# A change to a kernel

A Trainium2 kernel in raw Bass. Each change is traced through the code before it is run; then its result is given, and at the end why.

## The inputs

From the reference program:

~~~python
D_MODEL = 1024
BATCH = 1
SEQ = 512
DEPTH = 2
DEC_BATCH = 1
DEC_SEQ = 64
PAST_LEN = 512
CHUNK = 64
N_MIXERS = 2
N_SSD_LAYERS = (DEPTH + 1) // 2
N_CMLP_LAYERS = DEPTH // 2
SSD_D_INNER = 2 * D_MODEL
SSD_HEAD_DIM = 64
SSD_HEADS = SSD_D_INNER // SSD_HEAD_DIM
SSD_GROUPS = 8
SSD_STATE = 128
SSD_CONV = 4
SSD_CONV_DIM = SSD_D_INNER + 2 * SSD_GROUPS * SSD_STATE
SSD_IN_DIM = SSD_D_INNER + SSD_CONV_DIM + SSD_HEADS
CM_BLOCK = 128
CM_WIDTH = 2 * D_MODEL
CM_GROUPS = 8
FFN_HIDDEN = 4 * D_MODEL
DN_ALPHA = (2 * DEPTH) ** 0.25
DN_BETA = (8 * DEPTH) ** -0.25
LN_EPS = 1e-5
kernel_name = "hybrid_ssd_chunk_gmlp_streaming_step"
_drawn_inputs = setup_inputs
def setup_inputs(seed: int = 0) -> dict:
    key = jax.random.key(seed)
    ks = jax.random.split(key, 32)
    f32 = jnp.float32
    def nrm(k, shape, scale):
        return jax.random.normal(k, shape, f32) * scale
    nS, nC = N_SSD_LAYERS, N_CMLP_LAYERS
    dt0 = jnp.exp(jax.random.uniform(ks[8], (nS, SSD_HEADS), f32, np.log(1e-3), np.log(1e-1)))
    dt_bias = dt0 + jnp.log(-jnp.expm1(-dt0))
    return {
        "x_prompt": nrm(ks[0], (BATCH, SEQ, D_MODEL), 1.0),
        "x_sample": nrm(ks[1], (DEC_BATCH, DEC_SEQ, D_MODEL), 1.0),
        "state_ssm": nrm(ks[2], (nS, DEC_BATCH, SSD_HEADS, SSD_HEAD_DIM, SSD_STATE), 0.5),
        "state_conv": nrm(ks[3], (nS, DEC_BATCH, SSD_CONV - 1, SSD_CONV_DIM), 1.0),
        "ssd_w_in": nrm(ks[4], (nS, D_MODEL, SSD_IN_DIM), D_MODEL ** -0.5),
        "ssd_conv_w": nrm(ks[5], (nS, SSD_CONV, SSD_CONV_DIM), SSD_CONV ** -0.5),
        "ssd_conv_b": nrm(ks[6], (nS, SSD_CONV_DIM), 0.02),
        "ssd_dt_bias": dt_bias,
        "ssd_a_log": jnp.log(jax.random.uniform(ks[9], (nS, SSD_HEADS), f32, 1.0, 16.0)),
        "ssd_d": 1.0 + nrm(ks[10], (nS, SSD_HEADS), 0.1),
        "ssd_norm_w": 1.0 + nrm(ks[11], (nS, SSD_D_INNER), 0.02),
        "ssd_w_out": nrm(ks[12], (nS, SSD_D_INNER, D_MODEL), SSD_D_INNER ** -0.5 * DN_BETA),
        "cm_w_in": nrm(ks[13], (nC, D_MODEL, 2 * CM_WIDTH), D_MODEL ** -0.5),
        "cm_b_in": nrm(ks[14], (nC, 2 * CM_WIDTH), 0.02),
        "cm_ln_g": 1.0 + nrm(ks[15], (nC, CM_WIDTH), 0.02),
        "cm_ln_b": nrm(ks[16], (nC, CM_WIDTH), 0.02),
        "cm_w_s": nrm(ks[17], (nC, CM_GROUPS, CM_BLOCK, CM_BLOCK), CM_BLOCK ** -0.5),
        "cm_b_s": 1.0 + nrm(ks[18], (nC, CM_GROUPS, CM_BLOCK), 0.1),
        "cm_w_out": nrm(ks[19], (nC, CM_WIDTH, D_MODEL), CM_WIDTH ** -0.5 * DN_BETA),
        "ffn_w1": nrm(ks[20], (DEPTH, D_MODEL, FFN_HIDDEN), D_MODEL ** -0.5),
        "ffn_w2": nrm(ks[21], (DEPTH, FFN_HIDDEN, D_MODEL), FFN_HIDDEN ** -0.5 * DN_BETA),
        "ln1_g": 1.0 + nrm(ks[22], (DEPTH, D_MODEL), 0.02),
        "ln1_b": nrm(ks[23], (DEPTH, D_MODEL), 0.02),
        "ln2_g": 1.0 + nrm(ks[24], (DEPTH, D_MODEL), 0.02),
        "ln2_b": nrm(ks[25], (DEPTH, D_MODEL), 0.02),
    }
def setup_inputs(seed=0):
    import zlib
    import numpy as np
    out = dict(_drawn_inputs(seed))
    spreads = {}
    factors = {'ssd_norm_w': 7.215, 'cm_ln_g': 2.752, 'cm_ln_b': 2.901}
    for name, (base, spread) in spreads.items():
        noise = np.random.default_rng([zlib.crc32(name.encode()), seed]).standard_normal(out[name].shape)
        drawn = base * np.exp(spread * noise) if base else spread * noise
        out[name] = __import__('jax').numpy.asarray(drawn.astype(out[name].dtype))
    for name, factor in factors.items():
        out[name] = (out[name] * factor).astype(out[name].dtype)
    return out
~~~

## The kernel

This version passes the check below. Parts that the changes do not touch are left out, as marked.

~~~python
from contextlib import ExitStack
import concourse.bass as bass
from concourse import mybir
F32 = mybir.dt.float32
F32R = mybir.dt.float32r
ALU = mybir.AluOpType
ACT = mybir.ActivationFunctionType
P = 128
D = 1024
KT = D // P
# ... lines 11 to 16 stand in the diff
RAW = HALO + TP + HALO + TS
CONV = RAW - HALO
GROUPS, HPG, HD, NST = 8, 4, 64, 128
HEADS = GROUPS * HPG
Q = 128
NCH = 5
ALPHA = (2 * 2) ** 0.25
# ... lines 24 to 28 left out
U_SSD = 1
U_WOUT = U_SSD + 6 * GROUPS
U_FFN0 = U_WOUT + 16
U_V = U_FFN0 + 64
U_U = U_V + 16
U_CMOUT = U_U + 16
# ... lines 35 to 38 left out
PV_BU = PV_GRP + GROUPS * 4
PV_LN = PV_BU + 16
# ... lines 41 to 46 left out
ORDER = [0, 4, 1, 2, 3]
# ... lines 48 to 50 left out
def slot_turn(u):
    return (u if u < U_V else u - 16) // 2
FFN_BLOCKS = [("up", 0), ("up", 1), ("down", 0), ("up", 2), ("down", 1), ("up", 3), ("down", 2), ("down", 3)]
class Semaphores:
    def __init__(self, sem):
# ... lines 56 to 61 left out
        self.w_ready = sem("w_ready")
        self.gemm_done = sem("gemm_done")
# ... lines 64 to 83 left out
        self.hs_out = sem("hs_out")
        self.hp_out = sem("hp_out")
# ... lines 86 to 106 left out
        self.h_ready = sem("h_ready")
# ... lines 108 to 118 left out
        self.hid_ready = sem("hid_ready")
        self.hid_hi = sem("hid_hi")
        self.hid_lo = sem("hid_lo")
        self.res_ready = sem("res_ready")
        self.stat_zero = sem("stat_zero")
        self.sum1_ready = sem("sum1_ready")
        self.sqr_ready = sem("sqr_ready")
        self.sqr_b_ready = sem("sqr_b_ready")
        self.sum2_ready = sem("sum2_ready")
        self.stat_done = sem("stat_done")
        self.msq_ready = sem("msq_ready")
        self.var_ready = sem("var_ready")
        self.var_ln = sem("var_ln")
        self.rstd_ready = sem("rstd_ready")
        self.mr_ready = sem("mr_ready")
        self.nrm_a = sem("nrm_a")
        self.nrm_b = sem("nrm_b")
        self.nrm_b_pool = sem("nrm_b_pool")
        self.nrm_x = sem("nrm_x")
# ... lines 138 to 143 stand in the diff
        self.gam_in = sem("gam_in")
        self.bet_in = sem("bet_in")
        self.ws_in = sem("ws_in")
        self.bs_in = sem("bs_in")
        self.ws_masked = sem("ws_masked")
# ... lines 149 to 168 left out
class Memory:
    def __init__(self, nc, ctx):
        base = (nc.sbuf_base + 63) // 64 * 64
        end = nc.sbuf_usable_end
        self.at = base
        def put(name, shape, dt=F32, offset=None):
            n = 4
            for s in shape[1:]:
                n *= s
            where = self.at if offset is None else (offset + 31) // 32 * 32
            assert where + n <= end, (name, where + n - end)
# ... lines 180 to 187 stand in the diff
        self.hl = put("hl", [P, 16, T], F32R)
        w0 = self.at
        self.wraw = put("wraw", [P, RING, UNIT])
        self.wl = put("wl", [P, RING, UNIT], F32R, offset=w0)
        self.wh = put("wh", [P, RING, UNIT], F32R)
        self.pv = put("pv", [P, PV_N])
        self.ident = put("ident", [P, P])
        self.ones = put("ones", [P, P])
        self.causal = put("causal", [P, P])
        self.eps = put("eps", [P, 1])
# ... lines 198 to 200 left out
        t0 = self.at
# ... lines 202 to 233 left out
        row = T * 4
        self.r = put("r", [P, KT, T], offset=t0)
        self.rl = put("rl", [P, 2, T], offset=t0 + 8 * row)
        self.hq = put("hq", [P, 2, T], offset=t0 + 10 * row)
        self.s1 = put("s1", [P, 2, HT], offset=t0 + 12 * row)
        self.s2 = put("s2", [P, 2, HT], offset=t0 + 13 * row)
        self.msq = put("msq", [P, 2, HT], offset=t0 + 14 * row)
        self.rstd = put("rstd", [P, 2, HT], offset=t0 + 15 * row)
        self.mr = put("mr", [P, 2, HT], offset=t0 + 16 * row)
# ... lines 243 to 248 stand in the diff
        vrow = NTOK * P * 4
        self.v1 = put("v1", [P, 8, NTOK, P], offset=g0)
        self.v2 = put("v2", [P, 2, 16 * T], offset=h0)
        self.bb = put("bb", [P, CMW], offset=l0)
        g0 += 8 * vrow
        self.vm = put("vm", [P, 2, NTOK, P], offset=g0)
        g0 += 2 * vrow
        self.wsm = put("wsm", [P, BLK], offset=g0)
# ... lines 257 to 270 left out
        self.ps = ctx.enter_context(nc.psum_tensor("ps", [P, 8, 512], F32))
        self.acum_dram = nc.dram_tensor("acum_scratch", [HEADS, T], F32).ap()
        self.sem = S = Semaphores(lambda name: ctx.enter_context(nc.semaphore(name)))
        self.w_in = [S.w_in0, S.w_in1, S.w_in2, S.w_in3]
        self.slot_evac = [S.slot_evac0, S.slot_evac1]
        self.x_in = [S.x_in0, S.x_in1, S.x_in2, S.x_in3]
        self.vrow_out = [S.vrow_out0, S.vrow_out1]
def wait(engine, sem, value):
    if not isinstance(value, int) or value > 0:
        engine.wait_ge(sem, value)
def one(t, i):
    if isinstance(i, int):
        return t[:, i]
    v = t[:, bass.ds(i, 1)]
    if len(v.shape) == 3:
        return v.rearrange("p a t -> p (a t)")
    if len(v.shape) == 4:
# ... lines 288 to 294 stand in the diff
    return (h == 1 or k >= 4) if n == 3 else (h == 1 and k % 2 == 0)
# ... lines 296 to 316 stand in the diff
def state_out(m, n):
    if n == 1:
        return m.ps[:, 5, :].rearrange("p (h a) -> p h a", a=2 * HD)[:, :, HD:]
    return m.ps[:, 7, 0:HPG * HD].rearrange("p (h d) -> p h d", d=HD)
def halves(ap):
    return ap.rearrange("p (h t) -> p h t", h=2)
def bank_pair(m, s):
    return m.ps[:, 2 * s:2 * s + 2, 0:HT]
# ... lines 325 to 328 left out
def sync_program(sp, m, A):
    S = m.sem
# ... lines 331 to 337 left out
    def load(u, s):
        sp.wait_ge(S.gemm_done, u - 3)
# ... lines 340 to 345 left out
    for h in range(2):
        for k in range(0, KT, 2):
            wait_affine(sp, m, 3, h, k)
            wait_affine(sp, m, 3, h, k + 1)
            sp.dma_start(A["y"][:, k:k + 2, h * HT:(h + 1) * HT], m.r[:, k:k + 2, h * HT:(h + 1) * HT]).then_inc(S.y_out, 16)
# ... lines 351 to 354 left out
    sp.wait_ge(S.hs_out, 16 * GROUPS)
    sp.wait_ge(S.hp_out, 16 * GROUPS)
    sp.wait_ge(S.acum_out, 16)
def pool_program(pool, m, A):
    S = m.sem
    def split(u, s, arrived):
        pool.wait_ge(m.w_in[s], arrived)
        pool.tensor_tensor(m.tick[:, 1:2], m.tick[:, 0:1], m.tick[:, 0:1], ALU.add)
        pool.tensor_scalar(m.wh[:, s], m.wraw[:, s], 1.0, 1.0, ALU.mult, ALU.mult).then_inc(S.w_hi, 1)
        pool.wait_ge(S.w_hi, u + 1)
        pool.tensor_tensor(m.wl[:, s], m.wraw[:, s], m.wh[:, s], ALU.subtract).then_inc(S.w_ready, 1)
    def split_one(u):
        split(u, u % RING, 16 * (u // RING + 1))
    def run(u0, n):
        with pool.Fori(0, n) as i:
            for j in range(RING):
                u = u0 + j
                split(4 * i + u, u % RING, 16 * i + 16 * (u // RING + 1))
    def square_b6(n, u0):
        u = u0 + 6
        pool.wait_ge(m.slot_evac[u % 2], slot_turn(u) + 1)
        pool.wait_ge(S.sum2_ready, 10 * n + 5)
        r = half_of(m.r, 6, 1)
        pool.tensor_tensor(half_of(m.sqm, 0, 1), r, r, ALU.mult).then_inc(S.sqr_b_ready, 1)
    def x_lo(n, h, k):
        wait_affine(pool, m, n, h, k)
        pool.tensor_tensor(half_of(m.xl, k, h), m.xf[:, k % 4], half_of(m.xh, k, h), ALU.subtract
                           ).then_inc(S.x_lo_pool, 1)
    def norm(n, u0):
        split_one(u0)
# ... lines 385 to 398 stand in the diff
    pool.memset(m.causal[:, :], 1.0).then_inc(S.consts, 1)
    pool.memset(m.ones[:, :], 1.0).then_inc(S.consts, 1)
    pool.memset(m.eps[:, :], EPS).then_inc(S.consts, 1)
    pool.memset(m.tokd[:, NCH - 1, :], 0.0).then_inc(S.tokd_zero, 1)
# ... lines 403 to 407 left out
    pool.wait_ge(S.w_ready, 1)
    run(1, (U_FFN0 - 1) // RING)
    norm(0, U_FFN0)
    run(U_FFN0 + 4, (U_V - U_FFN0) // RING - 1)
    norm(1, U_V)
    run(U_V + 4, 1)
    pool.wait_ge(S.ws_in, 16)
    pool.affine_select(out=m.wst[:, :, :], in_=m.wst[:, :, :], compare_op=ALU.is_ge, fill=0.0, base=0,
                       pattern=[[0, 8], [1, BLK]], channel_multiplier=-1).then_inc(S.ws_masked, 1)
    run(U_V + 8, (U_FFN1 - U_V) // RING - 2)
    norm(2, U_FFN1)
# ... lines 419 to 427 stand in the diff
    mm = pe.matmul
    def products(out, w, k, x, start, stop):
        w_hi, w_lo = m.wh[:, w, k * P:(k + 1) * P], m.wl[:, w, k * P:(k + 1) * P]
# ... lines 431 to 437 stand in the diff
        steps = [(h, k) for h in range(2) for k in range(KT)] if each is None else \
            [(h, k) for k in range(KT) for h in range(2)]
# ... lines 440 to 454 stand in the diff
        pe.wait_ge(S.sum2_ready, 10 * n + 8 + 2 * h)
        mm(m.ps[:, 6 + h, 0:HT], m.ones[:, :], m.s2[:, h], start=True, stop=True).then_inc(S.stat_done, 1)
    def last_block(n, u0, xh, xl):
        run_few(u0, 6, xh, xl)
        for h in range(2):
            for u in (u0 + 6, u0 + 7):
                s = u % 2
                if h == 0:
# ... lines 463 to 488 stand in the diff
    pe.wait_ge(S.consts, 6)
    for c in range(NCH):
        n = TS if c == 4 else Q
        last = pe.transpose(m.ps[0:n, 4 + c // 4, (c % 4) * P:(c % 4) * P + P],
                            m.dtt[:, DT_OUT, c * Q:c * Q + n], m.ident[:, :])
    last.then_inc(S.tok_t, 1)
    run_few(6, 1, m.xh, m.xl)
    def chunk_in(g, n):
        t0, q = cols(n)
# ... lines 498 to 506 left out
        for j, tile in enumerate((0, 2, 3)):
            last = pe.transpose(b[0:q, (j + 1) * P:(j + 2) * P], m.act[:, tile, t0:t0 + q], m.ident[:, :])
        last.then_inc(S.s1_done, 1)
    def chunk_out(g, n):
        t0, q = cols(n)
# ... lines 512 to 524 left out
        for j in range(2):
            for p in range(2):
                e = 2 * j + p
                last = mm(yb[p * HD:(p + 1) * HD, j * Q:j * Q + q], m.xdt[0:q, k, e * HD:(e + 1) * HD],
                          m.dec[0:q, k, e, 0:q], start=True, stop=True)
            if n > 0:
                last = mm(yb[:, (2 + j) * Q:(2 + j) * Q + q], h[:, j * P:(j + 1) * P], m.act[:, 1, t0:t0 + q],
                          start=True, stop=True)
        last.then_inc(S.s_done, 1)
    def mean_squares(g):
        pe.wait_ge(S.sq_sum, g + 1)
        for h in range(2):
            last = mm(m.ps[:, 6 + h, 0:HT], m.ones[:, :], m.y[:, 0, h * HT:(h + 1) * HT], start=True, stop=True)
        last.then_inc(S.ms_done, 1)
    def group(g, even, first=False, last=False):
# ... lines 540 to 565 left out
    group(0, True, first=True)
    with pe.Fori(0, (GROUPS - 2) // 2) as i:
        group(2 * i + 1, False)
        group(2 * i + 2, True)
    pe.wait_ge(S.yn_lo, GROUPS // 2)
    group(GROUPS - 1, False, last=True)
    run_few(U_WOUT + 6, 2, m.hh[:, 0:8], m.hl[:, 0:8])
    pe.wait_ge(S.yn_lo, GROUPS)
# ... lines 574 to 582 stand in the diff
                pe.wait_ge(S.hid_lo, 32 * layer + 8 * (c + 1))
                if c == 3:
                    last_block(n + 1, u0 + 8 * b, m.hh[:, k:k + 8], m.hl[:, k:k + 8])
# ... lines 586 to 592 stand in the diff
        s, k = (U_V + kp) % RING, 2 * kp + kk
        out = m.ps[0:n, V_BANK[t], :]
        x_hi, x_lo = m.xh[:, k, t * P:t * P + n], m.xl[:, k, t * P:t * P + n]
        w_hi, w_lo = m.wh[:, s, kk * 512:kk * 512 + 512], m.wl[:, s, kk * 512:kk * 512 + 512]
        mm(out, x_hi, w_hi, start=(k == 0), stop=False)
        mm(out, x_hi, w_lo, start=False, stop=False)
        return mm(out, x_lo, w_hi, start=False, stop=(k == KT - 1))
    def v_first():
        layer_norm_sums(1, 1)
        for tiles_of in ((0, 1), (2, 3, 4)):
            h = 0 if tiles_of[0] == 0 else 1
            for k in range(KT):
                wait_x(pe, m, 1, h, k)
                pe.wait_ge(S.w_ready, U_V + k // 2 + 1)
                for t in tiles_of:
                    last = v_products(t, k // 2, k % 2)
                    if t == 4 and k % 2:
                        last.then_inc(S.gemm_done, 1)
                    elif t < 4 and k == KT - 1:
                        last.then_inc(S.v_done, 1)
    def v_block(b):
        for kp in range(4):
            pe.wait_ge(S.w_ready, 4 * b + (U_V + kp + 1))
            for t in range(NTOK):
                if kp == 0:
                    pe.wait_ge(S.v_gelu, 5 * b + (t - 4))
                for kk in range(2):
                    last = v_products(t, kp, kk)
                if kp == 3 and t < 4:
                    last.then_inc(S.v_done, 1)
            last.then_inc(S.gemm_done, 1)
# ... lines 624 to 643 left out
def scalar_program(act, m, A):
    S = m.sem
    f = act.activation
    act.dma_start(m.pv[:, :], A["pv"]).then_inc(S.pv_in, 16)
    act.dma_start(m.chalo[:, :, :, :], A["conv_halo"]).then_inc(S.chalo_in, 16)
    act.wait_ge(m.w_in[0], 16)
    f(m.wh[:, 0], m.wraw[:, 0], ACT.Copy).then_inc(S.w_hi, 1)
    for k in range(KT):
        act.wait_ge(m.x_in[k // 2], 16)
        f(m.xh[:, k], m.xr[:, k], ACT.Copy).then_inc(S.x_hi, 1)
# ... lines 654 to 692 left out
    def exp_acum(g):
        act.wait_ge(S.acb_in, 16 * g + 16)
        wait(act, S.h_ready, 5 * g)
        for p in range(2):
            at = slice(p * HD, (p + 1) * HD)
# ... lines 698 to 713 left out
    def round_y(g):
        at = slice(2 * g, 2 * g + 2) if isinstance(g, int) else bass.ds(2 * g, 2)
        act.wait_ge(S.yn_f, 2 * g + 2)
        f(m.hh[:, at], m.gy[:, :, :], ACT.Copy).then_inc(S.yn_hi, 1)
    act.wait_ge(S.x_lo, KT)
# ... lines 719 to 731 left out
    def group(g, more, first=False):
# ... lines 733 to 750 left out
        act.dma_start(dst, m.hsn[:, :]).then_inc(S.hs_out, 16)
# ... lines 752 to 756 left out
        act.dma_start(dst, m.hp[:, :]).then_inc(S.hp_out, 16)
        act.wait_ge(S.gate_ready, g + 1)
        f(m.y[:, :, :], m.gy[:, :, :], ACT.Square).then_inc(S.sq_ready, 1)
# ... lines 760 to 763 left out
    group(0, True, first=True)
    with act.Fori(1, GROUPS - 1) as g:
        group(g, True)
    group(GROUPS - 1, False)
    rms(GROUPS - 1)
    round_y(GROUPS - 1)
    act.wait_ge(S.ctail_ready, 2 * 4 * GROUPS)
    act.dma_start(A["conv_tail"], m.ctail[:, :, :, :, :]).then_inc(S.tail_out, 16)
    def square(n, idx):
        wait(act, S.sum2_ready, 10 * n + (idx - 1))
        j = idx % 2
# ... lines 775 to 780 stand in the diff
            act.wait_ge(m.slot_evac[(u0 + k) % 2], slot_turn(u0 + k) + 1)
            square(n, k)
        def square_half(j):
            act.wait_ge(S.res_half, 2 * n + j + 1)
            square(n, 6 + j)
        def square_b7():
            u = u0 + 7
# ... lines 788 to 800 stand in the diff
                return
            wait_centred(act, m, n, h, k)
            gain, bias = gain_and_bias(m, n, k)
            na = m.na[:, k % 4]
            if n == 3:
                f(half_of(m.r, k, h), na, ACT.Identity, bias=bias, scale=gain).then_inc(S.nrm_x, 1)
                return
            last = f(half_of(m.xh, k, h), na, ACT.Identity, bias=bias, scale=gain)
            if affine_by_act(n, h, k):
                wait_xf_slot(act, m, n, h, k)
                last = f(m.xf[:, k % 4], na, ACT.Identity, bias=bias, scale=gain)
            last.then_inc(S.nrm_x, 1)
# ... lines 813 to 840 left out
        for k in range(KT):
            tile(1, k)
    def ffn(layer, u0):
        for b, (kind, c) in enumerate(FFN_BLOCKS):
            if kind == "up":
                with act.Fori(0, 4) as i:
                    for j in range(2):
# ... lines 848 to 860 stand in the diff
        act.dma_start(m.bb[:, :], A["bias_v"].to_broadcast([P, CMW])).then_inc(S.bb_in, 16)
    layer_norm(1, U_V - 8, load_v_bias)
    wait_x(act, m, 1, 1, 6)
    wait_x(act, m, 1, 1, 7)
# ... lines 865 to 870 left out
    for part, place in ((0, "v1"), (1, "v2")):
        with act.Fori(0, 2) as i:
            for t in range(NTOK):
# ... lines 874 to 880 left out
                f(dst, m.ps[0:n, V_BANK[t], :].rearrange("p (m c) -> p m c", c=P), ACT.Gelu_apprx_tanh).then_inc(S.v_gelu, 1)
    act.wait_ge(S.v_mv, NTOK)
    f(m.vrs[:, :, :], m.vmv[:, :, 1:2], ACT.Ln, bias=m.eps[:, :]).then_inc(S.v_ln, 1)
    act.wait_ge(S.v_ln, 1)
    f(m.vrs[:, :, :], m.vrs[:, :, :], ACT.Exp, scale=-0.5).then_inc(S.v_rs, 1)
    def u_tile(i, j):
# ... lines 887 to 890 left out
        act.wait_ge(S.gemm_done, 2 * i + (u + 1))
        wait(act, S.uv_ready, 2 * i + (j - 1))
        bias = m.pv[:, bass.ds(2 * i + (PV_BU + j), 1)] if not isinstance(i, int) else m.pv[:, PV_BU + j:PV_BU + j + 1]
        f(halves(m.ug[:, j]), bank_pair(m, u % 2), ACT.Gelu_apprx_tanh, bias=bias).then_inc(m.slot_evac[u % 2], 1)
        act.wait_ge(S.uv_ready, 2 * i + (j + 1))
        f(one(m.hh, 2 * i + j), m.sb[:, j], ACT.Copy).then_inc(S.uv_hi, 1)
    u_tile(0, 0)
    u_tile(0, 1)
# ... lines 899 to 905 stand in the diff
    S = m.sem
    tt, ts, stt, cp = dve.tensor_tensor, dve.tensor_scalar, dve.scalar_tensor_tensor, dve.tensor_copy
    dve.wait_ge(S.w_hi, 1)
    tt(m.wl[:, 0], m.wraw[:, 0], m.wh[:, 0], ALU.subtract).then_inc(S.w_ready, 1)
    for k in range(KT):
        dve.wait_ge(S.x_hi, k + 1)
        tt(m.xl[:, k], m.xr[:, k], m.xh[:, k], ALU.subtract).then_inc(S.x_lo, 1)
    dve.wait_ge(S.x_lo, KT)
# ... lines 914 to 917 left out
    ts(m.nega[:, :], m.nega[:, :], -1.0, None, ALU.mult).then_inc(S.dt_dve, 1)
    dve.wait_ge(S.gemm_done, 1)
    ts(halves(d[:, 0]), bank_pair(m, 0), m.pv[:, PV_DTB:PV_DTB + 1], None, ALU.add).then_inc(m.slot_evac[0], 1)
    dve.wait_ge(S.dt_act, 3)
    ts(d[:, 3], d[:, 2], 1.0, None, ALU.add).then_inc(S.dt_dve, 1)
    dve.wait_ge(S.dt_dve, 2)
    ts(d[:, 5], d[:, 3], 1.0, None, ALU.subtract).then_inc(S.dt_dve, 1)
    dve.reciprocal(d[:, 6], d[:, 3]).then_inc(S.dt_dve, 1)
    dve.wait_ge(S.dt_dve, 4)
    tt(d[:, 5], d[:, 2], d[:, 5], ALU.subtract).then_inc(S.dt_dve, 1)
    dve.wait_ge(S.dt_dve, 5)
    tt(d[:, 5], d[:, 5], d[:, 6], ALU.mult).then_inc(S.dt_dve, 1)
    dve.wait_ge(S.dt_dve, 6)
    dve.wait_ge(S.dt_act, 4)
    stt(d[:, 1], d[:, 0], 0.0, d[:, 5], ALU.max, ALU.add).then_inc(S.dt_dve, 1)
    dve.wait_ge(S.dt_dve, 7)
    tt(d[:, 1], d[:, 1], d[:, 4], ALU.add).then_inc(S.dt_dve, 1)
    dve.wait_ge(S.dt_dve, 8)
    ts(d[:, 2], d[:, 1], m.nega[:, :], None, ALU.mult).then_inc(S.dt_dve, 1)
    dve.wait_ge(S.dt_dve, 9)
    dve.wait_ge(S.consts, 6)
    for c in range(NCH):
        q = TS if c == 4 else Q
        dve.tensor_tensor_scan(d[:, DT_OUT, c * Q:c * Q + q], m.ones[:, 0:q], d[:, 2, c * Q:c * Q + q],
                               0.0, ALU.mult, ALU.add).then_inc(S.dt_dve, 1)
# ... lines 943 to 949 left out
    def conv(g, j):
# ... lines 951 to 953 left out
        turn = slot_turn(u)
        dve.wait_ge(m.slot_evac[s], 3 * g + (turn + 1))
        dve.wait_ge(S.cpar_ready, g + 1)
        for b, at in enumerate((TP, RAW - HALO)):
            dst = m.ctail[:, g, j, b] if isinstance(g, int) else \
                m.ctail[:, bass.ds(g, 1), j, b].rearrange("p a c -> p (a c)")
            cp(dst, r[:, at:at + HALO]).then_inc(S.ctail_ready, 1)
# ... lines 961 to 963 left out
        ts(a, r[:, 0:CONV], m.cpar[:, j, 0:1], m.cpar[:, j, 4:5], ALU.mult, ALU.add).then_inc(S.conv_tap, 1)
# ... lines 965 to 967 left out
    def group_columns(g):
        dve.wait_ge(S.tokd_ready, 2)
        for dst, at in ((m.gdt, 0), (m.gac, HEADS)):
# ... lines 971 to 976 left out
        last = m.acb[:, :, 0:TP].rearrange("p h (c q) -> p c h q", q=Q)[:, :, :, Q - 1]
# ... lines 978 to 1002 left out
    def before(g, n):
        t0, q = cols(n)
# ... lines 1005 to 1011 left out
        for e in range(HPG):
            last = ts(m.dec[0:q, k, e, 0:q], m.acb[0:q, e, t0:t0 + q], m.gac[0:q, ORDER[n], e:e + 1], 0.0,
                      ALU.subtract, ALU.min)
        last.then_inc(S.dec_arg, 1)
    def operands(g, n):
        t0, q = cols(n)
# ... lines 1018 to 1033 left out
    def after(g, n):
        t0, q = cols(n)
# ... lines 1036 to 1054 left out
        for j in range(2):
            last = stt(m.y[:, j, t0:t0 + q], m.act[:, 2 + j, t0:t0 + q], m.skip[:, j:j + 1], yb[:, j * Q:j * Q + q],
# ... lines 1057 to 1079 left out
    def scale(g):
# ... lines 1081 to 1084 left out
    def split(g):
        at = slice(2 * g, 2 * g + 2) if isinstance(g, int) else bass.ds(2 * g, 2)
        dve.wait_ge(S.yn_hi, g + 1)
        tt(m.hl[:, at], m.gy[:, :, :], m.hh[:, at], ALU.subtract).then_inc(S.yn_lo, 1)
    def residual_first(u0, i, j, k=None):
# ... lines 1090 to 1096 left out
        stt(one(m.r, k), one(m.xl, k).bitcast(F32), ALPHA, one(m.r, k), ALU.mult, ALU.add
            ).then_inc(S.res_ready, 1)
    def group(g, more, first=False):
# ... lines 1100 to 1143 left out
    group(0, True, first=True)
# ... lines 1145 to 1147 left out
    def residual_add(u0, i, j, k=None):
        u = u0 + j
        s = u % 2
        r = halves(one(m.r, 2 * i + j if k is None else k))
        dve.wait_ge(S.gemm_done, 2 * i + (u + 1))
        dve.wait_ge(m.slot_evac[1 - s], i + (slot_turn(u - 1) + 1))
        tt(r, bank_pair(m, s), r, ALU.add).then_inc(m.slot_evac[s], 1)
    def block(u0, kind, n=0):
        if kind == "first":
            with dve.Fori(0, 4) as i:
# ... lines 1158 to 1164 stand in the diff
    def sums(n, idx, j, s1, s2, tile, sq):
        wait(dve, S.sum1_ready, 10 * n + idx)
        tt(s1, s1, tile, ALU.add).then_inc(S.sum1_ready, 1)
        if idx == 8:
            dve.wait_ge(S.sqr_b_ready, n + 1)
        else:
# ... lines 1171 to 1178 stand in the diff
        for k in range(6):
            u = u0 + k
# ... lines 1181 to 1186 stand in the diff
            dve.wait_ge(S.half_done, 2 * n + j + 1)
            tt(r, m.ps[:, 2 * s, 0:HT], r, ALU.add).then_inc(S.res_half, 1)
            dve.wait_ge(S.res_half, 2 * n + j + 1)
            sums(n, 6 + j, j, m.s1[:, 0], m.s2[:, 0], r, half_of(m.sqm, j, 0))
        def add_b(j):
            u = u0 + 6 + j
            r = half_of(m.r, 6 + j, 1)
            dve.wait_ge(S.gemm_done, u + 1)
            tt(r, m.ps[:, 2 * (u % 2) + 1, 0:HT], r, ALU.add).then_inc(m.slot_evac[u % 2], 1)
        def sums_b(j):
            u = u0 + 6 + j
# ... lines 1198 to 1211 stand in the diff
            wait_centred(dve, m, n, h, k)
            gain, bias = gain_and_bias(m, n, k)
            if n < 3:
                wait_xf_slot(dve, m, n, h, k)
            ts(m.xf[:, k % 4] if n < 3 else half_of(m.r, k, h), m.na[:, k % 4], gain, bias, ALU.mult, ALU.add).then_inc(S.nrm_f, 1)
# ... lines 1217 to 1223 stand in the diff
                    affine(h, k - 2)
# ... lines 1225 to 1231 stand in the diff
                    tt(na[:, 0], na[:, 0], m.mr[:, h], ALU.subtract).then_inc(S.nrm_b, 1)
                if k == 0 and after_first is not None:
# ... lines 1234 to 1239 stand in the diff
        add_b(0)
        sums_b(0)
        scaled_mean(0)
        add_b(1)
        if n < 3:
            tiles_normed(0, after_first=lambda: sums_b(1), before_second=lambda: variance(1))
        else:
            sums_b(1)
# ... lines 1248 to 1250 left out
    def ffn(layer, u0):
        for b, (kind, c) in enumerate(FFN_BLOCKS):
            if kind == "up":
                with dve.Fori(0, 4) as i:
# ... lines 1255 to 1271 stand in the diff
    ffn(0, U_FFN0)
    wait_x(dve, m, 1, 1, 6)
    wait_x(dve, m, 1, 1, 7)
    dve.memset(m.v1[TS:P, :, 4, :], 0.0).then_inc(S.v_zero, 1)
    dve.wait_ge(S.gemm_done, U_V)
    v2 = m.v2[TS:P, :, 8 * T:8 * T + 4 * NTOK * P].rearrange("p a (m t c) -> p a m t c", t=NTOK, c=P)
# ... lines 1278 to 1281 left out
    def v_bias(b, t):
# ... lines 1283 to 1285 left out
        else:
            dve.wait_ge(S.gemm_done, 4 * b + (U_V + 4))
        bank = m.ps[0:n, V_BANK[t], :]
        row = m.bb[0:n, bass.ds(512 * b, 512)] if not isinstance(b, int) else m.bb[0:n, 512 * b:512 * (b + 1)]
        tt(bank, bank, row, ALU.add).then_inc(S.v_bias, 1)
# ... lines 1291 to 1307 left out
    def norm_v(k, kv, j):
# ... lines 1309 to 1314 left out
        cut = (lambda x: x[:, k * P:(k + 1) * P]) if isinstance(k, int) else (lambda x: x[:, bass.ds(P * k, P)])
        dve.wait_ge(S.vm_n, k + 1)
        tt(m.vm[:, j], m.vm[:, j], repeat(cut(m.gam), NTOK), ALU.mult).then_inc(S.vm_g, 1)
        dve.wait_ge(S.vm_g, k + 1)
        tt(m.vm[:, j], m.vm[:, j], repeat(cut(m.bet), NTOK), ALU.add).then_inc(S.vm_ready, 1)
# ... lines 1320 to 1322 left out
    def mix(i, j):
        row = m.bsb[:, bass.ds(i, 1), :].rearrange("p a c -> p (a c)") if not isinstance(i, int) else m.bsb[:, i, :]
        u = U_U + j
        dve.wait_ge(S.mix_done, 2 * i + (j + 1))
        tt(m.sb[:, j, 0:TP].rearrange("p (n t) -> p n t", t=BLK),
           m.ps[:, 4 + 2 * j, :].rearrange("p (n t) -> p n t", t=BLK), repeat(row, 4), ALU.add).then_inc(S.s_bias, 1)
        tt(m.sb[:, j, TP:T], m.ps[:, 5 + 2 * j, 0:TS], row[:, 0:TS], ALU.add).then_inc(S.s_bias, 1)
        dve.wait_ge(S.s_bias, 4 * i + (2 * j + 2))
        dve.wait_ge(m.slot_evac[u % 2], i + (slot_turn(u) + 1))
        tt(m.sb[:, j], m.sb[:, j], m.ug[:, j], ALU.mult).then_inc(S.uv_ready, 1)
# ... lines 1333 to 1364 left out
    S = m.sem
# ... lines 1366 to 1374 left out
def encoder_program(nc, A):
    with ExitStack() as ctx:
        m = Memory(nc, ctx)
        A = dict(A, acum=m.acum_dram)
        block = ctx.enter_context(nc.Block())
# ... lines 1380 to 1399 left out
def kernel(x_prompt, x_sample, state_ssm, state_conv, ssd_w_in, ssd_conv_w, ssd_conv_b, ssd_dt_bias, ssd_a_log, ssd_d,
# ... lines 1401 to 1432 left out
    pv = f(np.concatenate([
# ... lines 1434 to 1470 left out
~~~

## The check

Each version is built for the chip and then run in the instruction-level simulator with its race detector on. The run must end, and the outputs must be finite and agree with the reference within bounds. A version can fail by a data race, a semaphore race, a deadlock, NaN or inf, wrong values, a read of memory that it has not written, or a refusal by the build. The simulator fills memory that was never written with NaN and refuses most reads of bytes that still belong to an earlier tile.

## Change 1, to the kernel above

~~~diff
--- before.py
+++ after.py
@@ -11,6 +11,7 @@
 TP, TS = 512, 64
 T = TP + TS
 HT = T // 2
+TX = T + 2
 UNIT = 1024
 RING = 4
 HALO = 3
@@ -138,6 +139,24 @@
         self.nrm_f = sem("nrm_f")
         self.half_done = sem("half_done")
         self.res_half = sem("res_half")
+        self.ext_hi = sem("ext_hi")
+        self.ext_lo = sem("ext_lo")
+        self.xt_hi = sem("xt_hi")
+        self.xt_lo = sem("xt_lo")
+        self.d_sums = sem("d_sums")
+        self.d_msq = sem("d_msq")
+        self.d_mean = sem("d_mean")
+        self.d_var = sem("d_var")
+        self.d_ln = sem("d_ln")
+        self.d_rstd = sem("d_rstd")
+        self.d_mr = sem("d_mr")
+        self.gain_ready = sem("gain_ready")
+        self.cd_ready = sem("cd_ready")
+        self.t_ready = sem("t_ready")
+        self.rl_ready = sem("rl_ready")
+        self.rn_scaled = sem("rn_scaled")
+        self.rn_centred = sem("rn_centred")
+        self.rn_ready = sem("rn_ready")
         self.x_lo_pool = sem("x_lo_pool")
         self.y_out = sem("y_out")
         self.bb_in = sem("bb_in")
@@ -180,8 +199,10 @@
             if offset is None:
                 self.at += (n + 31) // 32 * 32
             return nc.alloc_sbuf_tensor_at(name, shape, dt, offset=where)
-        self.xh = put("xh", [P, KT, T], F32R)
-        self.xl = put("xl", [P, KT, T], F32R)
+        self.xh_ext = put("xh", [P, KT, TX], F32R)
+        self.xl_ext = put("xl", [P, KT, TX], F32R)
+        self.xh = self.xh_ext[:, :, 0:T]
+        self.xl = self.xl_ext[:, :, 0:T]
         h0 = self.at
         self.hh = put("hh", [P, 16, T], F32R)
         l0 = self.at
@@ -243,6 +264,10 @@
         self.na = put("na", [P, 4, HT], offset=t0 + 17 * row)
         self.xf = put("xf", [P, 4, HT], offset=t0 + 19 * row)
         self.sqm = put("sqm", [P, 2, T], offset=t0 + 21 * row)
+        self.ta = put("ta", [P, 2, T], offset=t0 + 23 * row)
+        self.mean = put("mean", [P, 2, HT], offset=t0 + 25 * row)
+        self.again = put("again", [P, 2, 2 * KT], offset=t0 + 26 * row)
+        self.cd = put("cd", [P, 2, 2], offset=t0 + 26 * row + 128)
         self.gam = put("gam", [P, CMW], offset=t0)
         self.bet = put("bet", [P, CMW], offset=t0 + CMW * 4)
         g0 = t0 + 8 * row
@@ -288,7 +313,7 @@
         return v.rearrange("p a b t -> p (a b) t")
     return v.rearrange("p a b c t -> p (a b) c t")
 def wait_x(engine, m, n, h, k):
-    engine.wait_ge(m.sem.x_lo_pool, 16 * n + 8 * h + k + 1)
+    engine.wait_ge(m.sem.x_lo_pool, 16 * (n // 2) + 8 * h + k + 1)
 def half_of(t, k, h):
     return t[:, k, h * HT:(h + 1) * HT]
 def affine_by_act(n, h, k):
@@ -296,21 +321,29 @@
 def wait_affine(engine, m, n, h, k):
     by_act = affine_by_act(n, h, k)
     if n < 3:
-        engine.wait_ge(m.sem.nrm_x, 16 * n + 8 * h + k + 1)
+        engine.wait_ge(m.sem.nrm_x, 8 * h + k + 1)
     elif by_act:
-        engine.wait_ge(m.sem.nrm_x, 16 * 3 + 8 * h + k - 3)
+        engine.wait_ge(m.sem.nrm_x, 16 + 8 * h + k - 3)
     if not by_act:
-        engine.wait_ge(m.sem.nrm_f, 12 * n + (k + 1 if h == 0 else 8 + (k + 1) // 2))
+        engine.wait_ge(m.sem.nrm_f, 12 * (n // 2) + (k + 1 if h == 0 else 8 + (k + 1) // 2))
 def wait_centred(engine, m, n, h, k):
     if n < 3 or k % 2 == 0:
-        engine.wait_ge(m.sem.nrm_b, 8 * n + 4 * h + k // 2 + 1)
+        engine.wait_ge(m.sem.nrm_b, 8 * (n // 2) + 4 * h + k // 2 + 1)
     else:
         engine.wait_ge(m.sem.nrm_b_pool, 4 * h + (k + 1) // 2)
 def wait_xf_slot(engine, m, n, h, k):
-    if (n, h) != (0, 0) or k >= 4:
+    if (n, h) != (1, 0) or k >= 4:
         wait_x(engine, m, *four_before(n, h, k))
 def four_before(n, h, k):
-    return (n, h, k - 4) if k >= 4 else (n, 0, k + 4) if h else (n - 1, 1, k + 4)
+    return (n, h, k - 4) if k >= 4 else (n, 0, k + 4) if h else (n - 2, 1, k + 4)
+def ext_half(t, k, h):
+    return t[:, k, 0:HT] if h == 0 else t[:, k, HT:TX]
+def pv_pair(m, n):
+    at = PV_LN + 16 * n
+    return m.pv[:, at:at + KT], m.pv[:, at + KT:at + 2 * KT]
+def gain_bias_columns(m, n):
+    at = PV_LN + 16 * n
+    return m.pv[:, at:at + 2 * KT].rearrange("p (j k) -> p k j", j=2)
 def gain_and_bias(m, n, k):
     at = PV_LN + 16 * n + k
     return m.pv[:, at:at + 1], m.pv[:, at + 8:at + 9]
@@ -385,14 +418,15 @@
         split_one(u0 + 1)
         square_b6(n, u0 - 8)
         split_one(u0 + 2)
+        if n != 1:
+            split_one(u0 + 3)
+            return
         for k in range(KT):
-            if n == 1 and k == 4:
+            if k == 4:
                 split_one(u0 + 3)
             x_lo(n, 0, k)
         for k in range(KT):
             x_lo(n, 1, k)
-        if n != 1:
-            split_one(u0 + 3)
     pool.memset(m.tick[:, :], 0.0).then_inc(S.tick_zero, 1)
     pool.wait_ge(S.tick_zero, 1)
     pool.memset(m.ident[:, :], 0.0).then_inc(S.consts, 1)
@@ -419,9 +453,9 @@
     run(U_FFN1 + 4, (UNITS - U_FFN1) // RING - 1)
     square_b6(3, UNITS - 8)
     for h in range(2):
-        pool.wait_ge(S.mr_ready, 2 * 3 + h + 1)
+        pool.wait_ge(S.mr_ready, 2 + h + 1)
         for k in range(1, KT, 2):
-            pool.wait_ge(S.nrm_a, 8 * 3 + 4 * h + k // 2 + 1)
+            pool.wait_ge(S.nrm_a, 8 + 4 * h + k // 2 + 1)
             pool.tensor_tensor(m.na[:, k % 4], m.na[:, k % 4], m.mr[:, h], ALU.subtract).then_inc(S.nrm_b_pool, 1)
 def tensor_program(pe, m, A):
     S = m.sem
@@ -431,7 +465,7 @@
         mm(out, w_hi, x[0], start=start, stop=False)
         mm(out, w_hi, x[1], start=False, stop=False)
         return mm(out, w_lo, x[0], start=False, stop=stop)
-    def unit(u, w, turn, xh, xl, each=None):
+    def unit(u, w, turn, xh, xl, each=None, half=half_of):
         s = w % 2
         pe.wait_ge(S.w_ready, u + 1)
         wait(pe, m.slot_evac[s], turn)
@@ -440,15 +474,23 @@
         for h, k in steps:
             if each is not None and h == 0:
                 each(k)
-            last = products(m.ps[:, 2 * s + h, 0:HT], w, k, (half_of(xh, k, h), half_of(xl, k, h)), k == 0, k == KT - 1)
+            x = half(xh, k, h), half(xl, k, h)
+            last = products(m.ps[:, 2 * s + h, 0:x[0].shape[-1]], w, k, x, k == 0, k == KT - 1)
         last.then_inc(S.gemm_done, 1)
-    def run_few(u0, n, xh, xl):
+    def run_few(u0, n, xh, xl, half=half_of):
         for u in range(u0, u0 + n):
-            unit(u, u % RING, slot_turn(u), xh, xl)
-    def run(u0, n, xh, xl):
+            unit(u, u % RING, slot_turn(u), xh, xl, half=half)
+    def run(u0, n, xh, xl, half=half_of):
         with pe.Fori(0, n) as i:
             for j in range(RING):
-                unit(4 * i + (u0 + j), (u0 + j) % RING, 2 * i + slot_turn(u0 + j), xh, xl)
+                unit(4 * i + (u0 + j), (u0 + j) % RING, 2 * i + slot_turn(u0 + j), xh, xl, half=half)
+    def deferred_sums(n):
+        for h in range(2):
+            pe.wait_ge(S.sum1_ready, 10 * n + 8 + 2 * h)
+            mm(m.ps[:, 4 + h, 0:HT], m.ones[:, :], m.s1[:, h], start=True, stop=True)
+            pe.wait_ge(S.sum2_ready, 10 * n + 8 + 2 * h)
+            last = mm(m.ps[:, 6 + h, 0:HT], m.ones[:, :], m.s2[:, h], start=True, stop=True)
+        last.then_inc(S.d_sums, 1)
     def layer_norm_sums(n, h):
         pe.wait_ge(S.sum1_ready, 10 * n + 8 + 2 * h)
         mm(m.ps[:, 4 + h, 0:HT], m.ones[:, :], m.s1[:, h], start=True, stop=True)
@@ -463,26 +505,25 @@
                     pe.wait_ge(S.w_ready, u + 1)
                     pe.wait_ge(m.slot_evac[s], slot_turn(u))
                 for k in range(KT):
-                    if (h, u, k) == (1, u0 + 6, 6):
+                    if n % 2 and (h, u, k) == (1, u0 + 6, 6):
                         layer_norm_sums(n, 0)
                     last = products(m.ps[:, 2 * s + h, 0:HT], u % RING, k, (half_of(xh, k, h), half_of(xl, k, h)),
                                     k == 0, k == KT - 1)
                 last.then_inc(S.gemm_done if h else S.half_done, 1)
-    def first_pair(n, u0):
-        layer_norm_sums(n, 1)
+    def first_unit(n, u):
+        s = u % 2
         for h in range(2):
+            pe.wait_ge(S.xt_lo, 5 * n + 8 + 2 * h)
+            if h == 0:
+                pe.wait_ge(S.w_ready, u + 1)
+                pe.wait_ge(m.slot_evac[s], slot_turn(u))
+            else:
+                deferred_sums(n)
+                pe.wait_ge(S.ext_lo, n // 2 + 1)
             for k in range(KT):
-                wait_x(pe, m, n, h, k)
-                for u in (u0, u0 + 1):
-                    s = u % 2
-                    if k == 0:
-                        pe.wait_ge(S.w_ready, u + 1)
-                        if h == 1:
-                            pe.wait_ge(m.slot_evac[s], slot_turn(u))
-                    last = products(m.ps[:, 2 * s + h, 0:HT], u % RING, k, (half_of(m.xh, k, h), half_of(m.xl, k, h)),
-                                    k == 0, k == KT - 1)
-                    if h == 1 and k == KT - 1:
-                        last.then_inc(S.gemm_done, 1)
+                x = ext_half(m.xh_ext, k, h), ext_half(m.xl_ext, k, h)
+                last = products(m.ps[:, 2 * s + h, 0:x[0].shape[-1]], u % RING, k, x, k == 0, k == KT - 1)
+        last.then_inc(S.gemm_done, 1)
     unit(0, 0, 0, m.xh, m.xl, each=lambda k: pe.wait_ge(S.x_lo, k + 1))
     run_few(1, 5, m.xh, m.xl)
     pe.wait_ge(S.dt_dve, DT_STEPS)
@@ -574,9 +615,9 @@
     last_block(0, U_WOUT + 8, m.hh[:, 8:16], m.hl[:, 8:16])
     def ffn(layer, u0):
         n = 2 * layer
-        first_pair(n, u0)
-        run_few(u0 + 2, 2, m.xh, m.xl)
-        run(u0 + 4, 3, m.xh, m.xl)
+        first_unit(n, u0)
+        run_few(u0 + 1, 3, m.xh_ext, m.xl_ext, ext_half)
+        run(u0 + 4, 3, m.xh_ext, m.xl_ext, ext_half)
         for b, (kind, c) in enumerate(FFN_BLOCKS):
             k = 8 * (c % 2)
             if kind == "down":
@@ -586,7 +627,7 @@
                 else:
                     run(u0 + 8 * b, 2, m.hh[:, k:k + 8], m.hl[:, k:k + 8])
             elif b > 1:
-                run(u0 + 8 * b, 2, m.xh, m.xl)
+                run(u0 + 8 * b, 2, m.xh_ext, m.xl_ext, ext_half)
     ffn(0, U_FFN0)
     def v_products(t, kp, kk):
         n = TS if t == 4 else P
@@ -775,6 +816,33 @@
         out, src = (m.sqm[:, j], m.r[:, idx]) if idx < 6 else \
             (half_of(m.sqm, j, 0), half_of(m.r, idx, 0))
         f(out, src, ACT.Square).then_inc(S.sqr_ready, 1)
+    def layer_norm_deferred(n, u0):
+        d = n // 2
+        gain, bias = pv_pair(m, n)
+        act.wait_ge(S.res_ready, 8 * (d + 1))
+        f(m.xh_ext[:, :, T:TX], gain_bias_columns(m, n), ACT.Copy).then_inc(S.ext_hi, 1)
+        def round_scaled(k, h=None):
+            cut = (lambda t: t[:, k]) if h is None else (lambda t: half_of(t, k, h))
+            f(cut(m.xh), cut(m.r), ACT.Identity, scale=gain[:, k:k + 1]).then_inc(S.xt_hi, 1)
+        for k in range(6):
+            act.wait_ge(m.slot_evac[(u0 + k) % 2], slot_turn(u0 + k) + 1)
+            square(n, k)
+            round_scaled(k)
+        for j in range(2):
+            act.wait_ge(S.res_half, 2 * n + j + 1)
+            square(n, 6 + j)
+            round_scaled(6 + j, 0)
+        for j in range(2):
+            act.wait_ge(m.slot_evac[(u0 + 6 + j) % 2], slot_turn(u0 + 6 + j) + 1)
+            round_scaled(6 + j, 1)
+        f(half_of(m.sqm, 1, 1), half_of(m.r, 7, 1), ACT.Square).then_inc(S.sqr_ready, 1)
+        act.wait_ge(S.d_sums, d + 1)
+        f(m.msq[:, :, :], m.ps[:, 4:6, 0:HT], ACT.Square, scale=1.0 / D).then_inc(S.d_msq, 1)
+        f(m.mean[:, :, :], m.ps[:, 4:6, 0:HT], ACT.Copy, scale=1.0 / D).then_inc(S.d_mean, 1)
+        act.wait_ge(S.d_var, 2 * d + 2)
+        f(m.msq[:, :, :], m.msq[:, :, :], ACT.Ln, bias=m.eps[:, :]).then_inc(S.d_ln, 1)
+        act.wait_ge(S.d_ln, d + 1)
+        f(m.rstd[:, :, :], m.msq[:, :, :], ACT.Exp, scale=-0.5).then_inc(S.d_rstd, 1)
     def layer_norm(n, u0, between=None):
         act.wait_ge(S.stat_zero, 2 * n + 2)
         for k in range(6):
@@ -788,13 +856,13 @@
             act.wait_ge(m.slot_evac[u % 2], slot_turn(u) + 1)
             f(half_of(m.sqm, 1, 1), half_of(m.r, 7, 1), ACT.Square).then_inc(S.sqr_ready, 1)
         def mean_squared(h):
-            act.wait_ge(S.stat_done, 2 * n + h + 1)
+            act.wait_ge(S.stat_done, 2 * (n // 2) + h + 1)
             f(m.msq[:, h], m.ps[:, 4 + h, 0:HT], ACT.Square, scale=1.0 / D).then_inc(S.msq_ready, 1)
         def log_variance(h):
-            act.wait_ge(S.var_ready, 4 * n + 2 * h + 2)
+            act.wait_ge(S.var_ready, 4 * (n // 2) + 2 * h + 2)
             f(m.msq[:, h], m.msq[:, h], ACT.Ln, bias=m.eps[:, :]).then_inc(S.var_ln, 1)
         def inverse_deviation(h):
-            act.wait_ge(S.var_ln, 2 * n + h + 1)
+            act.wait_ge(S.var_ln, 2 * (n // 2) + h + 1)
             f(m.rstd[:, h], m.msq[:, h], ACT.Exp, scale=-0.5).then_inc(S.rstd_ready, 1)
         def tile(h, k):
             if n == 3 and not affine_by_act(n, h, k):
@@ -848,13 +916,22 @@
                         u = u0 + 8 * b + j
                         before = 32 * layer + 8 * c + j
                         act.wait_ge(S.gemm_done, 2 * i + (u + 1))
+                        f(m.cd[:, j], m.ps[:, 2 * (u % 2) + 1, HT:HT + 2], ACT.Copy).then_inc(S.cd_ready, 1)
+                        act.wait_ge(S.t_ready, 2 * i + (before + 1))
+                        f(m.rl[:, j], m.ta[:, j], ACT.Relu, bias=m.cd[:, j, 1:2], scale=-1.0).then_inc(S.rl_ready, 1)
+                        act.wait_ge(S.rl_ready, 2 * i + (before + 1))
                         if before >= 2:
-                            act.wait_ge(S.hid_ready, 2 * i + (before - 1))
-                        f(halves(m.rl[:, j]), bank_pair(m, u % 2), ACT.Relu).then_inc(m.slot_evac[u % 2], 1)
-                        act.wait_ge(S.hid_ready, 2 * i + (before + 1))
-                        f(one(m.hh, 2 * i + (8 * (c % 2) + j)), m.hq[:, j], ACT.Copy).then_inc(S.hid_hi, 1)
+                            act.wait_ge(S.hid_lo, 2 * i + (before - 1))
+                        f(m.hq[:, j], m.rl[:, j], ACT.Square).then_inc(S.hid_ready, 1)
+                        f(one(m.hh, 2 * i + (8 * (c % 2) + j)), m.rl[:, j], ACT.Square).then_inc(S.hid_hi, 1)
+                        if c < 2 and j == 1:
+                            k = i + 4 * c
+                            act.wait_ge(S.gain_ready, layer + 1)
+                            act.wait_ge(S.rn_centred, i + (8 * layer + 4 * c + 1))
+                            f(one(m.r, k), one(m.r, k), ACT.Identity, bias=m.again[:, layer, bass.ds(i + (KT + 4 * c), 1)],
+                              scale=m.again[:, layer, bass.ds(k, 1)]).then_inc(S.rn_ready, 1)
     act.wait_ge(S.tail_out, 16)
-    layer_norm(0, U_WOUT + 8)
+    layer_norm_deferred(0, U_WOUT + 8)
     ffn(0, U_FFN0)
     def load_v_bias():
         act.wait_ge(S.gemm_done, U_V)
@@ -899,7 +976,7 @@
     with act.Fori(1, 8) as i:
         u_tile(i, 0)
         u_tile(i, 1)
-    layer_norm(2, U_CMOUT + 8)
+    layer_norm_deferred(2, U_CMOUT + 8)
     ffn(1, U_FFN1)
     layer_norm(3, UNITS - 8)
 def vector_program(dve, m, A):
@@ -1158,7 +1235,7 @@
                 residual_first(u0, i, 0)
                 residual_first(u0, i, 1)
         else:
-            dve.wait_ge(S.res_ready, 8 * (n + 1))
+            dve.wait_ge(S.rn_ready, 8 * (n // 2 + 1))
             with dve.Fori(0, 4) as i:
                 residual_add(u0, i, 0)
                 residual_add(u0, i, 1)
@@ -1171,8 +1248,23 @@
             dve.wait_ge(S.sqr_ready, 9 * n + min(idx, 8) + 1)
         wait(dve, S.sum2_ready, 10 * n + idx)
         tt(s2, s2, sq, ALU.add).then_inc(S.sum2_ready, 1)
+    def scaled_lo(n, turn, k, h=None):
+        cut = (lambda t: t[:, k]) if h is None else (lambda t: half_of(t, k, h))
+        dve.wait_ge(S.xt_hi, 5 * n + turn)
+        stt(cut(m.xl), cut(m.r), gain_and_bias(m, n, k)[0], cut(m.xh).bitcast(F32), ALU.mult, ALU.subtract
+            ).then_inc(S.xt_lo, 1)
     def layer_norm(n, u0):
-        dve.wait_ge(S.res_ready, 8 * (n + 1))
+        deferred = n % 2 == 0
+        if deferred:
+            at = PV_LN + 16 * n
+            dve.wait_ge(S.hs_out, 16 * GROUPS)
+            dve.wait_ge(S.hp_out, 16 * GROUPS)
+            ts(m.again[:, n // 2], m.pv[:, at:at + 2 * KT], ALPHA, None, ALU.mult).then_inc(S.gain_ready, 1)
+            dve.wait_ge(S.res_ready, 8 * (n // 2 + 1))
+            dve.wait_ge(S.ext_hi, n // 2 + 1)
+            tt(m.xl_ext[:, :, T:TX], gain_bias_columns(m, n), m.xh_ext[:, :, T:TX], ALU.subtract).then_inc(S.ext_lo, 1)
+        else:
+            dve.wait_ge(S.rn_ready, 8 * (n // 2 + 1))
         dve.memset(m.s1[:, :, :], 0.0).then_inc(S.stat_zero, 1)
         dve.memset(m.s2[:, :, :], 0.0).then_inc(S.stat_zero, 1)
         dve.wait_ge(S.stat_zero, 2 * n + 2)
@@ -1181,6 +1273,8 @@
             residual_add(u, 0, 0, k)
             dve.wait_ge(m.slot_evac[u % 2], slot_turn(u) + 1)
             sums(n, k, k % 2, m.s1[:, :, :], m.s2[:, :, :], halves(m.r[:, k]), halves(m.sqm[:, k % 2]))
+            if deferred:
+                scaled_lo(n, k + 1, k)
         def add_a(j):
             s = (u0 + 6 + j) % 2
             r = half_of(m.r, 6 + j, 0)
@@ -1198,14 +1292,16 @@
             dve.wait_ge(m.slot_evac[u % 2], slot_turn(u) + 1)
             sums(n, 8 + j, j, m.s1[:, 1], m.s2[:, 1], half_of(m.r, 6 + j, 1), half_of(m.sqm, j, 1))
         def variance(h):
-            dve.wait_ge(S.msq_ready, 2 * n + h + 1)
+            q = n // 2
+            dve.wait_ge(S.msq_ready, 2 * q + h + 1)
             stt(m.msq[:, h], m.ps[:, 6 + h, 0:HT], 1.0 / D, m.msq[:, h], ALU.mult, ALU.subtract).then_inc(S.var_ready, 1)
-            dve.wait_ge(S.var_ready, 4 * n + 2 * h + 1)
+            dve.wait_ge(S.var_ready, 4 * q + 2 * h + 1)
             ts(m.msq[:, h], m.msq[:, h], 0.0, None, ALU.max).then_inc(S.var_ready, 1)
         def scaled_mean(h):
-            dve.wait_ge(S.rstd_ready, 2 * n + h + 1)
+            q = n // 2
+            dve.wait_ge(S.rstd_ready, 2 * q + h + 1)
             stt(m.mr[:, h], m.ps[:, 4 + h, 0:HT], 1.0 / D, m.rstd[:, h], ALU.mult, ALU.mult).then_inc(S.mr_ready, 1)
-            dve.wait_ge(S.mr_ready, 2 * n + h + 1)
+            dve.wait_ge(S.mr_ready, 2 * q + h + 1)
         def affine(h, k):
             if affine_by_act(n, h, k):
                 return
@@ -1217,7 +1313,7 @@
         def tiles_normed(h, after_first=None, before_second=None):
             for k in range(0, KT, 2):
                 na = m.na[:, k % 4:k % 4 + 2]
-                if (n, h) != (0, 0) or k >= 4:
+                if (n, h) != (1, 0) or k >= 4:
                     wait_affine(dve, m, *four_before(n, h, k + 1))
                 tt(na, m.r[:, k:k + 2, h * HT:(h + 1) * HT], repeat(m.rstd[:, h], 2), ALU.mult).then_inc(S.nrm_a, 1)
                 if k > 0:
@@ -1225,7 +1321,7 @@
                     affine(h, k - 1)
                 if k == 2 and before_second is not None:
                     before_second()
-                dve.wait_ge(S.nrm_a, 8 * n + 4 * h + k // 2 + 1)
+                dve.wait_ge(S.nrm_a, 8 * (n // 2) + 4 * h + k // 2 + 1)
                 if n < 3:
                     tt(na, na, repeat(m.mr[:, h], 2), ALU.subtract).then_inc(S.nrm_b, 1)
                 else:
@@ -1234,6 +1330,26 @@
                     after_first()
             affine(h, KT - 2)
             affine(h, KT - 1)
+        if deferred:
+            d = n // 2
+            add_a(0)
+            scaled_lo(n, 7, 6, 0)
+            add_a(1)
+            scaled_lo(n, 8, 7, 0)
+            add_b(0)
+            sums_b(0)
+            scaled_lo(n, 9, 6, 1)
+            add_b(1)
+            scaled_lo(n, 10, 7, 1)
+            sums_b(1)
+            dve.wait_ge(S.d_msq, d + 1)
+            stt(m.msq[:, :, :], m.ps[:, 6:8, 0:HT], 1.0 / D, m.msq[:, :, :], ALU.mult, ALU.subtract).then_inc(S.d_var, 1)
+            dve.wait_ge(S.d_var, 2 * d + 1)
+            ts(m.msq[:, :, :], m.msq[:, :, :], 0.0, None, ALU.max).then_inc(S.d_var, 1)
+            dve.wait_ge(S.d_mean, d + 1)
+            dve.wait_ge(S.d_rstd, d + 1)
+            tt(m.mr[:, :, :], m.mean[:, :, :], m.rstd[:, :, :], ALU.mult).then_inc(S.d_mr, 1)
+            return
         add_a(0)
         add_a(1)
         variance(0)
@@ -1255,17 +1371,29 @@
                     for j in range(2):
                         u = u0 + 8 * b + j
                         done = 32 * layer + 8 * c + j
+                        ta = m.ta[:, j]
+                        dve.wait_ge(S.cd_ready, 2 * i + (done + 1))
+                        if done >= 2:
+                            dve.wait_ge(S.rl_ready, 2 * i + (done - 1))
+                        stt(halves(ta), m.mean[:, :, :], m.cd[:, j, 0:1], bank_pair(m, u % 2), ALU.mult, ALU.subtract
+                            ).then_inc(m.slot_evac[u % 2], 1)
                         dve.wait_ge(m.slot_evac[u % 2], i + (slot_turn(u) + 1))
-                        if done >= 2:
-                            dve.wait_ge(S.hid_lo, 2 * i + (done - 1))
-                        tt(m.hq[:, j], m.rl[:, j], m.rl[:, j], ALU.mult).then_inc(S.hid_ready, 1)
+                        tt(halves(ta), halves(ta), m.rstd[:, :, :], ALU.mult).then_inc(S.t_ready, 1)
+                        if c < 2 and j == 1:
+                            r = halves(one(m.r, i + 4 * c))
+                            turn = 8 * layer + 4 * c + 1
+                            tt(r, r, m.rstd[:, :, :], ALU.mult).then_inc(S.rn_scaled, 1)
+                            dve.wait_ge(S.d_mr, layer + 1)
+                            dve.wait_ge(S.rn_scaled, i + turn)
+                            tt(r, r, m.mr[:, :, :], ALU.subtract).then_inc(S.rn_centred, 1)
                         dve.wait_ge(S.hid_hi, 2 * i + (done + 1))
+                        dve.wait_ge(S.hid_ready, 2 * i + (done + 1))
                         k = 2 * i + (8 * (c % 2) + j)
                         tt(one(m.hl, k), m.hq[:, j], one(m.hh, k), ALU.subtract).then_inc(S.hid_lo, 1)
             elif c == 3:
                 layer_norm(2 * layer + 1, u0 + 8 * b)
             else:
-                block(u0 + 8 * b, "first" if c == 0 else "add", 2 * layer + 1)
+                block(u0 + 8 * b, "add", 2 * layer + 1)
     residual_first(U_WOUT + 6, 0, 0, 6)
     residual_first(U_WOUT + 6, 0, 1, 7)
     layer_norm(0, U_WOUT + 8)
~~~

### Trace

1. Hunks in order.
   - `TX = T + 2` is 578.
   - Eighteen semaphores are added.
   - `xh` and `xl` become 578-wide tensors, with views 0:576.
   - `ta`, `mean`, `again` and `cd` are placed at rows 23 to 26 after `t0`.
   - The wait helpers divide n by 2, and `four_before` steps n by 2.
   - Pool `norm` makes x_lo only for n == 1.
   - PE units take a `half` function. `first_pair` becomes `first_unit` plus `deferred_sums` (banks 4 to 7).
   - ACT gains `layer_norm_deferred`, and its FFN up loop is rewritten.
   - DVE gains `scaled_lo`, a deferred branch and a new up loop. Down block 0 becomes "add", waiting on `rn_ready`.

2. Arithmetic. With x = g·(r−mean)·rstd + b, the product is rstd·(W(g r) − mean·Wg) + Wb. Columns 576 and 577 carry g and b: `gain_bias_columns` turns 16 pv columns into [P, 8, 2], gain first. DVE forms mean·c − G, multiplies by rstd, and ACT applies `ACT.Relu, bias=m.cd[:, j, 1:2], scale=-1.0`. This equals relu(x-product). The residual becomes r·rstd − mean·rstd, then times ALPHA·g plus ALPHA·b. `again[:, layer, k]` is the gain and index 8+k the bias. Both match.

3. Bytes. 8·578·4 = 18496, a multiple of 32, so only 64 bytes are added per tensor. Row = 2304. `ta` takes rows 23 and 24, `mean` is 2·288·4 = 2304 (row 25), `again` is 128 bytes at row 26, and `cd` follows at +128. None overlaps `sqm` (rows 21, 22). The far end is t0+60048. Lines 202 to 233 and 257 to 270 are left out, so the overlaid SSD and CM buffers and the limit cannot be totalled.

4. Does the sliced view break `one(m.xh, i)` with a dynamic i? It merges "a t" with a of size 1 and step 578. The passing code merges `m.ctail[:, bass.ds(g, 1), j, b]` the same way, where the step of a is also not the length of c. The form is therefore accepted.

5. PE operands. h=0 has 288 columns, h=1 has 290, at most 512 and inside one 2 KiB bank. The columns at HT:HT+2 of bank 2s+1 are written by the same group, start to stop. ACT reads them after `gemm_done` 2i+u+1. DVE reads the pair only after `cd_ready`, so the two never meet on the bank, and PE refills the slot only after `slot_evac`, which DVE now increments once per unit. DVE `stt` has one PSUM input, mean being in SBUF. Unit count: 1 + 3 + 12 = 16, two up blocks.

6. Deferred norm, n=0, base units u0..u0+7. ACT waits `res_ready` 8, so every `residual_first` has read xh and xl before they are overwritten, and PE's earlier reads lie behind gemm_done. For k=0: DVE adds, `slot_evac` rises, ACT squares and rounds (xt_hi 1), and DVE sums then `scaled_lo` waits 1. For k=5: 6. Then halves: 7, 8 (h 0), 9, 10 (h 1). DVE uses turns 7, 8, 9, 10 in the same order as ACT. For n=2 the base is 5n = 10, which matches ten per call. `sqr_ready` gives 6+2+1 = 9 per n. `sqm[:,1]` half 1 is rewritten after square(n,7) waited for sum2_ready 10n+6, which covers idx 5.

7. A cycle here? DVE at sums_b(0) needs Pool's `square_b6`, which needs slot_evac from add_b(0), already issued, and splits of u0 and u0+1, whose loads need gemm_done u0-3 and u0-2. Those units come before the last halves. add_b(1) needs gemm_done u0 from `last_block`, which waits on nothing new. PE `first_unit` h=0 waits xt_lo 8, h=1 waits 10 and the sums 10n+8 and 10n+10, then releases d_sums. ACT d_msq leads to DVE d_var 2d+2, ACT Ln, Exp, then DVE d_mr. No cycle. PE reads s1, s2 before d_sums, and the n=1 memsets follow DVE's wait on d_msq.

8. Extension columns. ACT ext_hi, DVE waits it, ext_lo, PE waits `S.ext_lo, n // 2 + 1` before h=1. For layer 1 the rewrite follows res_ready 16, long after up3 of layer 0.

9. FFN up loop, unit N=2i+done. Trip N=0: ACT copies cd, DVE writes ta and rescales (t_ready 1), ACT relus (rl_ready 1) and squares into hq and hh, DVE writes hl. Now N=2 in layer 0, c=0: `if done >= 2` is false, so does ta[:,0] get overwritten under the relu of N=0? cd_ready 3 comes from ACT after ACT waited rl_ready 1 and 2, so it is ordered. Likewise hq[:,0] is rewritten by ACT without the hid_lo wait. DVE's t_ready 3 follows its hl read of N=0 on a strict FIFO engine, and the passing code signals several DVE writes by the last alone, as in `last.then_inc(S.dec_arg, 1)`. cd[:,0] at N=2: the stt of N=0 finished before t_ready 1. At N=31 the wait is hid_lo 30, met by unit 29. All closed.

10. The j == 1 extras. At i=0, c=0: rn_scaled 1, rn_centred 1, ACT waits i+1, giving rn_ready 1. At i=3, c=1: value 8. Layer 1 starts at 9. DVE issues rn_centred before waiting hid_hi, so ACT cannot block it. Adds wait rn_ready 8 or 16, and the two callers of that wait have n = 1, 3. r's earlier readers are covered by xt_hi 10, sqr_ready and sqr_b_ready.

11. Rebased counts. `res_ready` now counts only n=0 and n=2: 8, 16. nrm_x: 16 from n=1, so (3,0,4) waits 17. nrm_f: 12 from n=1, then k+1. nrm_b, nrm_a: 8 then 8+. mr_ready, stat_done, msq_ready: 2 per odd n. `stat_zero` still grows 2 for every n. wait_x for n=1 is 1..16, and Pool makes exactly 16. xf and na are first used at (1,0), k<4 unguarded, with no earlier reader. (3,0,0) waits on (1,1,5): nrm_f 11 of 12. Consistent.

12. Banks 4 to 7 in `deferred_sums`: n=1 overwrites them after DVE's d_mr, which waited d_mean and d_rstd. Bank reads by ACT (4, 5) and DVE (6, 7) are distinct from PE's slots 0 to 3.

13. Overlays. `again` is written early, after `S.hs_out` and `S.hp_out` reach 128, so the outgoing DMA reads of `hsn` and `hp` are finished. mean, ta and cd follow ACT's `tail_out`. Whether a CM load (ws, bs) lands in rows 23 to 26 during layer 0 depends on omitted lines and stays unverified.

14. Weighing: no fault is found in the printed lines. The riskiest new access is ACT writing hq[:,j] with no hid_lo wait in the first block. `act.wait_ge(S.t_ready, 2 * i + (before + 1))` closes it. The remaining doubt is the unseen overlay and space. The forecast is a pass.

Verdict before the run: it passes the check (chance of passing: 77 in 100).

### Result

The version passed the check.

## Why change 1 passed

A near version failed with a data race:

~~~text
RaceCondition: Single-core race (core 0)
WRITE(again_109) without proper synchronization with prior op READ(hp_78) that updates hp_out to 128, but this WRITE only waited on hp_out >= 112. The prior op is SDMA packets on HWDGE queue of Activation (qActDynamicHW) engines 0,1,2,3,4,5,6,7,8,9,10,11,12,13,14,15 (#34 on engine 0).
Prior Instruction I-908 : ACT DMACopy wait:S[h_ready]>=40 out=[dt.float32@out_ssm_p_set+1792:[[2048, 128], [1, 256]]] in=[dt.float32@hp_78_set:[[256, 128], [1, 256]]] queue=qActDynamicHW mode=Copy oob_is_err=True cce_op=AluOpType.bypass single_packet=False ant_dge_precooked=True  update:S[hp_out]+=16
[cut]
~~~

From that version to this one:

~~~diff
--- before.py
+++ after.py
@@ -1258,4 +1258,6 @@
         if deferred:
             at = PV_LN + 16 * n
+            dve.wait_ge(S.hs_out, 16 * GROUPS)
+            dve.wait_ge(S.hp_out, 16 * GROUPS)
             ts(m.again[:, n // 2], m.pv[:, at:at + 2 * KT], ALPHA, None, ALU.mult).then_inc(S.gain_ready, 1)
             dve.wait_ge(S.res_ready, 8 * (n // 2 + 1))
~~~

The risky new access is the early write of `again`. DVE issues `ts(m.again[:, n // 2], ...)` before its `res_ready` wait in the deferred branch; without the two waits in front of it, the last SSD state DMAs may still be reading SBUF at that point.

The near version lacked the two waits. Its message names WRITE(again_109) against READ(hp_78) by the Activation-queue DMA I-908, which takes `hp_out` to 128. DVE was known only to be past 112, which is seven groups of 16. The deciding rule comes from the message: the write must be ordered after the DMA that reads the same bytes. The DMA skill page agrees that only the full increment means the transfer is finished. `dve.wait_ge(S.hp_out, 16 * GROUPS)` waits for 16·8 = 128 and closes the pair.

No run removes the `hs_out` wait alone (not run). The placement of `hp` is in left-out lines, so the overlap is known from the message. The kernel before the change had no `again`. The waits in `sync_program` hold back only that engine, not DVE.

`mean`, `ta` and `cd` are written later, behind ACT's `tail_out` wait. In the FFN loop, ACT's write of `hq` follows `t_ready`, which DVE raises after its earlier `hl` subtraction.

On a chip. No chip run of this version is shown, and a pass in the simulator leaves that open.

The trace in hindsight. The forecast was right. Step 13 decided it: `again` is written after `S.hs_out` and `S.hp_out` reach 128, and 16·8 is 128. Step 14 ranked the `hq` write as riskiest instead, though the near version's run failed at `again`. Step 13 also left open the overlay of CM loads on rows 23 to 26, and step 3 left open the space total; both rested on left-out lines, and the pass settles them for the build and the simulator. Step 4 leaned on the unprinted shape of `ctail`; the pass settles that the build accepts the sliced views. Step 9's reliance on DVE order for `hq` is settled for the checker only.

To carry over. When a change puts a new buffer in a reused SBUF region and writes it early, check that the writing engine is ordered after the full completion of every outgoing DMA that still reads those bytes, as by a wait of its own; a wait on another engine's queue does not by itself hold it back.
